# A change to a kernel

A Trainium2 kernel in Tile. Each change is traced through the code before it is run; then its result is given, and at the end why.

## The reference

~~~python
import math
import jax, jax.numpy as jnp
from jax import lax
import numpy as np
D_MODEL = 2048
BATCH = 1
SEQ = 256
DEPTH = 1
MLA_HEADS = 8
QK_NOPE = 128
QK_ROPE = 64
V_HEAD = 128
Q_LORA = 512
KV_LORA = 512
ROPE_THETA = 10000.0
SWA_Q_HEADS = 16
SWA_KV_HEADS = 2
SWA_GROUP = SWA_Q_HEADS // SWA_KV_HEADS
SWA_HEAD_DIM = 64
WINDOW = 128
BLOCK = 128
REL_BUCKETS = 32
REL_MAX_DIST = 128
MLP_HIDDEN = 4 * D_MODEL
EPS = 1e-6
MLA_WIDTH = MLA_HEADS * V_HEAD
SWA_WIDTH = SWA_Q_HEADS * SWA_HEAD_DIM
MIX_WIDTH = MLA_WIDTH + SWA_WIDTH
SWA_KV_WIDTH = SWA_KV_HEADS * SWA_HEAD_DIM
IN_WIDTH = Q_LORA + KV_LORA + QK_ROPE + SWA_WIDTH + 2 * SWA_KV_WIDTH
IN_SPLIT_POINTS = (
    Q_LORA,
    Q_LORA + KV_LORA,
    Q_LORA + KV_LORA + QK_ROPE,
    Q_LORA + KV_LORA + QK_ROPE + SWA_WIDTH,
    Q_LORA + KV_LORA + QK_ROPE + SWA_WIDTH + SWA_KV_WIDTH,
)
kernel_name = "hymba_mla_swa_sink_t5_relu2"
def rms_norm(x, g):
    xf = x.astype(jnp.float32)
    xf = xf * lax.rsqrt(jnp.mean(xf * xf, axis=-1, keepdims=True) + EPS)
    return (xf * g.astype(jnp.float32)).astype(x.dtype)
def rope_angles(positions):
    inv = 1.0 / (ROPE_THETA ** (jnp.arange(0, QK_ROPE, 2, dtype=jnp.float32) / QK_ROPE))
    ang = positions.astype(jnp.float32)[..., None] * inv
    return jnp.cos(ang), jnp.sin(ang)
def apply_rope(x, cos, sin):
    xf = x.astype(jnp.float32)
    x1, x2 = xf[..., : QK_ROPE // 2], xf[..., QK_ROPE // 2:]
    out = jnp.concatenate([x1 * cos - x2 * sin, x2 * cos + x1 * sin], axis=-1)
    return out.astype(x.dtype)
def t5_bucket(dist):
    n = jnp.maximum(dist, 0)
    max_exact = REL_BUCKETS // 2
    n_safe = jnp.maximum(n, 1).astype(jnp.float32)
    large = max_exact + (jnp.log(n_safe / max_exact) / math.log(REL_MAX_DIST / max_exact)
                         * (REL_BUCKETS - max_exact)).astype(jnp.int32)
    large = jnp.minimum(large, REL_BUCKETS - 1)
    return jnp.where(n < max_exact, n, large)
def mla_attention(c_q, c_kv, k_rope_raw, cos, sin, q_a_norm, w_q_b, kv_a_norm, w_kv_b):
    B, S, _ = c_q.shape
    nb = S // BLOCK
    q = (rms_norm(c_q, q_a_norm) @ w_q_b).reshape(B, S, MLA_HEADS, QK_NOPE + QK_ROPE)
    q_nope = q[..., :QK_NOPE]
    q_rope = apply_rope(q[..., QK_NOPE:], cos[:, :, None, :], sin[:, :, None, :])
    k_rope = apply_rope(k_rope_raw, cos, sin)
    kv = (rms_norm(c_kv, kv_a_norm) @ w_kv_b).reshape(B, S, MLA_HEADS, QK_NOPE + V_HEAD)
    k_nope, v = kv[..., :QK_NOPE], kv[..., QK_NOPE:]
    qn_blocks = q_nope.reshape(B, nb, BLOCK, MLA_HEADS, QK_NOPE).transpose(1, 0, 2, 3, 4)
    qr_blocks = q_rope.reshape(B, nb, BLOCK, MLA_HEADS, QK_ROPE).transpose(1, 0, 2, 3, 4)
    key_idx = jnp.arange(S)
    scale = (QK_NOPE + QK_ROPE) ** -0.5
    def block_fn(args):
        qn, qr, blk = args
        s = (jnp.einsum('bqhd,bkhd->bhqk', qn, k_nope)
             + jnp.einsum('bqhr,bkr->bhqk', qr, k_rope)).astype(jnp.float32) * scale
        q_idx = blk * BLOCK + jnp.arange(BLOCK)
        causal = key_idx[None, :] <= q_idx[:, None]
        s = jnp.where(causal, s, -jnp.inf)
        p = jax.nn.softmax(s, axis=-1).astype(v.dtype)
        return jnp.einsum('bhqk,bkhd->bqhd', p, v)
    out = lax.map(block_fn, (qn_blocks, qr_blocks, jnp.arange(nb)))
    return out.transpose(1, 0, 2, 3, 4).reshape(B, S, MLA_WIDTH)
def _band(t):
    prev = jnp.concatenate([jnp.zeros_like(t[:, :1]), t[:, :-1]], axis=1)
    return jnp.concatenate([prev, t], axis=2)
def swa_sink_attention(q, k, v, positions, rel_bias, sinks):
    B, S, _ = q.shape
    nb = S // BLOCK
    q = q.reshape(B, nb, BLOCK, SWA_KV_HEADS, SWA_GROUP, SWA_HEAD_DIM)
    k_band = _band(k.reshape(B, nb, BLOCK, SWA_KV_HEADS, SWA_HEAD_DIM))
    v_band = _band(v.reshape(B, nb, BLOCK, SWA_KV_HEADS, SWA_HEAD_DIM))
    pos = positions.reshape(B, nb, BLOCK)
    pos_band = _band(pos)
    s = jnp.einsum('bnqhgd,bnkhd->bnhgqk', q, k_band).astype(jnp.float32) * (SWA_HEAD_DIM ** -0.5)
    bucket = t5_bucket(pos[:, :, :, None] - pos_band[:, :, None, :])
    bias = rel_bias.astype(jnp.float32)[bucket]
    bias = bias.reshape(B, nb, BLOCK, 2 * BLOCK, SWA_KV_HEADS, SWA_GROUP).transpose(0, 1, 4, 5, 2, 3)
    s = s + bias
    qi = jnp.arange(BLOCK)[:, None] + BLOCK
    kj = jnp.arange(2 * BLOCK)[None, :]
    d = qi - kj
    in_window = (d >= 0) & (d < WINDOW)
    key_global = jnp.arange(nb)[:, None, None] * BLOCK + kj[None] - BLOCK
    valid = in_window[None] & (key_global >= 0)
    s = jnp.where(valid[None, :, None, None], s, -jnp.inf)
    sink = sinks.astype(jnp.float32).reshape(SWA_KV_HEADS, SWA_GROUP)[None, None, :, :, None, None]
    m = jnp.maximum(jnp.max(s, axis=-1, keepdims=True), sink)
    e = jnp.exp(s - m)
    p = e / (jnp.sum(e, axis=-1, keepdims=True) + jnp.exp(sink - m))
    out = jnp.einsum('bnhgqk,bnkhd->bnqhgd', p.astype(v_band.dtype), v_band)
    return out.reshape(B, S, SWA_WIDTH)
def setup_inputs(seed: int = 0) -> dict:
    key = jax.random.key(seed)
    ks = jax.random.split(key, 16)
    f32 = jnp.float32
    def w(k, shape, fan_in):
        return jax.random.normal(k, shape, f32) * (fan_in ** -0.5)
    def gain(k, shape):
        return 1.0 + 0.05 * jax.random.normal(k, shape, f32)
    x = jax.random.normal(ks[0], (BATCH, SEQ, D_MODEL), f32)
    offset = jax.random.randint(ks[1], (BATCH, 1), 0, 1024, dtype=jnp.int32)
    positions = offset + jnp.arange(SEQ, dtype=jnp.int32)[None, :]
    return {
        "x": x,
        "positions": positions,
        "rel_bias": 0.5 * jax.random.normal(ks[2], (REL_BUCKETS, SWA_Q_HEADS), f32),
        "attn_norm": gain(ks[3], (DEPTH, D_MODEL)),
        "w_in": w(ks[4], (DEPTH, D_MODEL, IN_WIDTH), D_MODEL),
        "q_a_norm": gain(ks[5], (DEPTH, Q_LORA)),
        "w_q_b": w(ks[6], (DEPTH, Q_LORA, MLA_HEADS * (QK_NOPE + QK_ROPE)), Q_LORA),
        "kv_a_norm": gain(ks[7], (DEPTH, KV_LORA)),
        "w_kv_b": w(ks[8], (DEPTH, KV_LORA, MLA_HEADS * (QK_NOPE + V_HEAD)), KV_LORA),
        "sinks": 0.5 * jax.random.normal(ks[9], (DEPTH, SWA_Q_HEADS), f32),
        "w_out": w(ks[10], (DEPTH, MIX_WIDTH, D_MODEL), MIX_WIDTH),
        "mlp_norm": gain(ks[11], (DEPTH, D_MODEL)),
        "w_up": w(ks[12], (DEPTH, D_MODEL, MLP_HIDDEN), D_MODEL),
        "w_down": w(ks[13], (DEPTH, MLP_HIDDEN, D_MODEL), MLP_HIDDEN),
        "final_norm": gain(ks[14], (D_MODEL,)),
    }
def reference(x, positions, rel_bias, attn_norm, w_in, q_a_norm, w_q_b, kv_a_norm, w_kv_b,
              sinks, w_out, mlp_norm, w_up, w_down, final_norm):
    h = x
    cos, sin = rope_angles(positions)
    for l in range(DEPTH):
        a = rms_norm(h, attn_norm[l])
        proj = a @ w_in[l]
        c_q, c_kv, k_rope, q_s, k_s, v_s = jnp.split(proj, IN_SPLIT_POINTS, axis=-1)
        y_mla = mla_attention(c_q, c_kv, k_rope, cos, sin,
                              q_a_norm[l], w_q_b[l], kv_a_norm[l], w_kv_b[l])
        y_swa = swa_sink_attention(q_s, k_s, v_s, positions, rel_bias, sinks[l])
        h = h + jnp.concatenate([y_mla, y_swa], axis=-1) @ w_out[l]
        m = rms_norm(h, mlp_norm[l])
        h = h + jnp.square(jax.nn.relu(m @ w_up[l])) @ w_down[l]
    return rms_norm(h, final_norm)
_drawn_inputs = setup_inputs
def setup_inputs(seed=0):
    import zlib
    import numpy as np
    out = dict(_drawn_inputs(seed))
    spreads = {}
    factors = {'attn_norm': 3.331, 'q_a_norm': 8.0, 'kv_a_norm': 6.024, 'sinks': 25.35, 'mlp_norm': 3.975}
    for name, (base, spread) in spreads.items():
        noise = np.random.default_rng([zlib.crc32(name.encode()), seed]).standard_normal(out[name].shape)
        drawn = base * np.exp(spread * noise) if base else spread * noise
        out[name] = __import__('jax').numpy.asarray(drawn.astype(out[name].dtype))
    for name, factor in factors.items():
        out[name] = (out[name] * factor).astype(out[name].dtype)
    return out
~~~

## The kernel

This version passes the check below. Parts that the changes do not touch are left out, as marked.

~~~python
import math
from contextlib import ExitStack
import concourse.bass as bass
import concourse.tile as tile
from concourse import bass_utils, mybir
from concourse.masks import make_identity
from concourse._compat import with_exitstack
F32 = mybir.dt.float32
F32R = mybir.dt.float32r
U8 = mybir.dt.uint8
I32 = mybir.dt.int32
AF = mybir.ActivationFunctionType
ALU = mybir.AluOpType
P = 128
S = 256
D = 2048
KC = D // P
NH_MLA = 8
NH_SWA = 16
LORA = 512
LC = LORA // P
HID = 8192
NQ = 4
QC = HID // NQ // P
EPS = 1e-6
NEG = -1e30
MAGIC = 12582912.0
WH = 1024
def _split_two_pi(bits=6, n=6):
    parts = []
    rest = 2.0 * math.pi
    for _ in range(n - 1):
        e = math.floor(math.log2(abs(rest)))
        q = 2.0 ** (e - bits + 1)
        v = round(rest / q) * q
        parts.append(v)
        rest -= v
    parts.append(rest)
    return parts
# ... lines 40 to 58 left out
):
    nc = tc.nc
    cpool = ctx.enter_context(tc.tile_pool(name="const", bufs=1))
    wpool = ctx.enter_context(tc.tile_pool(name="wpool", bufs=4))
    big = ctx.enter_context(tc.tile_pool(name="big", bufs=1))
    work = ctx.enter_context(tc.tile_pool(name="work", bufs=2))
    psd = ctx.enter_context(tc.tile_pool(name="psd", bufs=4, space=bass.MemoryType.PSUM))
    pss = ctx.enter_context(tc.tile_pool(name="pss", bufs=2, space=bass.MemoryType.PSUM))
    pst = ctx.enter_context(tc.tile_pool(name="pst", bufs=2, space=bass.MemoryType.PSUM))
    def dense_ps(name):
        return psd.tile([P, 512], F32, tag="d", name=name)
    def score_ps(name):
        return pss.tile([P, 512], F32, tag="s", name=name)
    def misc_ps(name):
        return pst.tile([P, 512], F32, tag="t", name=name)
    h = big.tile([P, KC, S], F32, tag="h", name="h")
    xs = big.tile([P, KC, 2 * S], F32R, tag="A", name="xs")
    g_sb = cpool.tile([P, 136], F32, name="g_sb")
    c_sb = cpool.tile([P, 4], F32, name="c_sb")
    G_ATTN, G_Q, G_KV, G_MLP, G_FIN = 0, 16, 20, 24, 40
    warm = cpool.tile([P, 1], F32, name="warm")
# ... lines 80 to 82 left out
    def load_part(src, n, name):
        raw = wpool.tile([P, WH], F32, tag="raw", name=f"raw_{name}")
        hi = wpool.tile([P, WH], F32R, tag="whi", name=f"hi_{name}")
        lo = wpool.tile([P, WH], F32R, tag="wlo", name=f"lo_{name}")
        nc.sync.dma_start(raw[:, :n], src)
        nc.scalar.copy(hi[:, :n], raw[:, :n])
        nc.vector.tensor_tensor(lo[:, :n], raw[:, :n], hi.bitcast(F32)[:, :n], op=ALU.subtract)
        return hi, lo
    def load_block(src, name):
        return [load_part(src[:, i * WH:(i + 1) * WH], WH, f"{name}_{i}") for i in range(2)]
    def mm_chunk(ps, w, col, act, k, first, last):
        hi, lo = w[col // WH]
        col = col % WH
        nc.tensor.matmul(ps[:, 0:2 * S], lhsT=hi[:, col:col + P], rhs=act(k, 0, 2 * S),
                         start=first, stop=False)
        nc.tensor.matmul(ps[:, S:2 * S], lhsT=lo[:, col:col + P], rhs=act(k, 0, S),
                         start=False, stop=last)
    def mm_tile(name, w, off, act, ks):
        ps = dense_ps(name)
        n = len(ks)
        for i, k in enumerate(ks):
            mm_chunk(ps, w, off + i * P, act, k, i == 0, i == n - 1)
        return ps
    def view(t):
        return lambda k, a, b: t[:, k, a:b]
    def evac_sum(ps, name):
        t = work.tile([P, S], F32, tag="evt", name=f"t_{name}", bufs=3)
        nc.scalar.copy(t, ps[:, S:2 * S])
        return t
    def split_scaled(dst, src, gcol):
        nc.scalar.activation(dst[:, 0:S], src, AF.Copy, scale=gcol)
        nc.vector.scalar_tensor_tensor(dst[:, S:2 * S], src, gcol, dst.bitcast(F32)[:, 0:S],
                                       op0=ALU.mult, op1=ALU.subtract)
    def split(dst, src):
        nc.scalar.copy(dst[:, 0:S], src)
        nc.vector.tensor_tensor(dst[:, S:2 * S], src, dst.bitcast(F32)[:, 0:S], op=ALU.subtract)
    def tmp1(name):
        return work.tile([P, S], F32, tag="t1", name=name, bufs=5)
    def rot(shape, dt, name):
        return work.tile(shape, dt, tag="rot", name=name, bufs=4)
    ident = cpool.tile([P, P], F32, name="ident")
    make_identity(nc, ident)
    ones = cpool.tile([P, P], F32, name="ones")
    nc.gpsimd.memset(ones, 1.0)
    mask_own = cpool.tile([P, P], F32, name="mask_own")
    nc.gpsimd.affine_select(out=mask_own, in_=ones, pattern=[[-1, P]], compare_op=ALU.is_ge,
                            fill=0.0, base=0, channel_multiplier=1)
    mask_ownT = cpool.tile([P, P], F32, name="mask_ownT")
    nc.gpsimd.affine_select(out=mask_ownT, in_=ones, pattern=[[1, P]], compare_op=ALU.is_ge,
                            fill=0.0, base=0, channel_multiplier=-1)
    mask_prevT = cpool.tile([P, P], F32, name="mask_prevT")
    nc.gpsimd.affine_select(out=mask_prevT, in_=ones, pattern=[[-1, P]], compare_op=ALU.is_gt,
                            fill=0.0, base=0, channel_multiplier=1)
    causal = cpool.tile([P, 3 * P], F32, name="causal")
# ... lines 137 to 144 left out
    nsink = cpool.tile([P, NH_SWA], F32, name="nsink")
    pos_sb = work.tile([P, 2 + S], I32, tag="pos", name="pos_sb", bufs=1)
# ... lines 147 to 149 left out
    def square_sum(acc, src, first, name, eng=nc.gpsimd):
        if first:
            nc.scalar.activation(acc, src, AF.Square)
        else:
            sq = work.tile([P, S], F32, tag="sq", name=f"sq_{name}", bufs=2)
            nc.scalar.activation(sq, src, AF.Square)
            eng.tensor_tensor(acc, acc, sq, op=ALU.add)
    def new_acc(name):
        return work.tile([P, S], F32, tag="acc", name=f"acc_{name}", bufs=2)
    def token_sums(acc_row, name):
        ps = misc_ps(f"ts_{name}")
        for b in range(2):
            nc.tensor.matmul(ps[:, b:b + 1], lhsT=acc_row[:, b * P:(b + 1) * P],
                             rhs=ones[:, 0:1], start=True, stop=True)
        return ps
    def small(name, w=2):
        return work.tile([P, w], F32, tag=f"sm_{name}", name=name, bufs=1)
    def rsqrt_small(v, name):
        s = small(f"sq_{name}")
        nc.scalar.activation(s, v, AF.Sqrt)
        y = small(f"y_{name}")
        nc.vector.reciprocal(y, s)
        t = small(f"nt_{name}")
        nc.vector.tensor_tensor(t, y, y, op=ALU.mult)
        nc.vector.scalar_tensor_tensor(t, t, -0.5, v, op0=ALU.mult, op1=ALU.mult)
        nc.vector.scalar_tensor_tensor(y, t, 1.5, y, op0=ALU.add, op1=ALU.mult)
        return y
    def bcast_ps(v, name):
        ps = misc_ps(f"bc_{name}")
        for b in range(2):
            dg = work.tile([P, P], F32, tag="diag", name=f"dg_{name}_{b}", bufs=2)
            nc.vector.tensor_scalar(dg, ident, v[:, b:b + 1], None, op0=ALU.mult)
            nc.tensor.matmul(ps[:, b * P:(b + 1) * P], lhsT=ones, rhs=dg, start=True, stop=True)
        return ps
    def mean_eps(acc_row, n, name):
        ps = token_sums(acc_row, name)
        v = small(f"ms_{name}")
        nc.vector.tensor_scalar(v, ps[:, 0:2], 1.0 / n, EPS, op0=ALU.mult, op1=ALU.add)
        return v
    n_i = rot([P, 3, P], I32, "n_i")
    n_f = rot([P, 3, P], F32, "n_f")
# ... lines 191 to 208 left out
    stats = big.tile([P, 12, S], F32, tag="B", name="stats")
    accx = stats[:, 0:4, :]
    def x_squares(i):
        xi = h[:, 4 * i:4 * i + 4, :]
        if i == 0:
            nc.scalar.activation(accx, xi, AF.Square)
        else:
            sqx = stats[:, 4 + 4 * (i % 2):8 + 4 * (i % 2), :]
            nc.scalar.activation(sqx, xi, AF.Square)
            nc.gpsimd.tensor_tensor(accx, accx, sqx, op=ALU.add)
    GROUPS = ((0, 1), (1, 1)) + tuple((c, 2) for c in range(2, KC, 2))
# ... lines 220 to 234 left out
    rel_hi = cpool.tile([P, 64], F32R, name="rel_hi")
    rel_lo = cpool.tile([P, 64], F32R, name="rel_lo")
# ... lines 237 to 239 left out
    lanes = [work.tile([P, 4096], U8, tag="e4", name=f"lanes{i}", bufs=2) for i in range(2)]
# ... lines 241 to 248 left out
    rstd_x = cpool.tile([P, S], F32, name="rstd_x")
    nc.vector.tensor_copy(rstd_x, rx_ps[:, 0:S])
    rstd_x8 = cpool.tile([P, S], F32, name="rstd_x8")
    nc.vector.tensor_scalar(rstd_x8, rx_ps[:, 0:S], 0.125, None, op0=ALU.mult)
    bias = big.tile([P, 2, NH_SWA, P], F32, tag="C", name="bias")
    biasT = big.tile([64, 2, 16, P], F32, tag="B", name="biasT")
# ... lines 255 to 268 left out
    def bias_load():
        for i in range(2):
            for qh in range(2):
                nc.gpsimd.dma_start(bias[qh * 64:(qh + 1) * 64, i, :, :],
                                    scratch2[2 * i + qh].rearrange("h q c -> q h c"))
            if i == 0:
                nc.gpsimd.affine_select(out=bias[:, 0, :, :], in_=bias[:, 0, :, :],
                                        pattern=[[0, NH_SWA], [-1, P]], compare_op=ALU.is_ge,
                                        fill=NEG, base=0, channel_multiplier=1)
    def sum_evac(dst, ps, name):
        t = evac_sum(ps, name)
        nc.vector.tensor_tensor(dst, ps[:, 0:S], t, op=ALU.add)
    def scaled_evac(dst, ps, rstd, name):
        t = evac_sum(ps, name)
        nc.vector.tensor_tensor(t, ps[:, 0:S], t, op=ALU.add)
        nc.vector.tensor_tensor(dst, t, rstd, op=ALU.mult)
    q_sb = {}
    lo_h, hi_h = slice(0, 64), slice(64, 128)
    kk = cpool.tile([P, 2, 2, S], F32R, name="kk")
    kt = tmp1("kt")
    vT = tmp1("vT")
    for t in range(2):
        q_sb[t] = work.tile([P, S], F32, tag="q_s", name=f"q_s{t}", bufs=8)
    first = ((kt, rstd_x), (vT, rstd_x), (q_sb[0], rstd_x8), (q_sb[1], rstd_x8))
    for j, (dst, rs) in enumerate(first):
        scaled_evac(dst, ps0[j], rs, f"in0_{j}")
    for kv, src in ((0, lo_h), (1, hi_h)):
# ... lines 296 to 298 left out
        for dst in (src, other):
            nc.vector.tensor_tensor(kk[dst, kv, 1, :], kt[src, :], kk.bitcast(F32)[src, kv, 0, :],
                                    op=ALU.subtract)
    v_sc = cpool.tile([P, 2, 2, 2, P], F32, name="v_sc")
# ... lines 303 to 309 left out
    def q_tile(t, ps):
        q = work.tile([P, S], F32, tag="q_s", name=f"q_s{t}", bufs=8)
        scaled_evac(q, ps, rstd_x8, f"q{t}")
        q_sb[t] = q
    y_s = {}
    pair_state = {}
    def swa_scores(t):
        kv = t // 4
        qv = q_sb[t]
        qs = work.tile([P, 2, S], F32R, tag="qs", name=f"qs{t}", bufs=2)
        for j, src in ((0, lo_h), (1, hi_h)):
            nc.scalar.copy(qs[src, j, :], qv[src, :])
        for j, src, dst in ((0, lo_h, hi_h), (1, hi_h, lo_h)):
# ... lines 323 to 333 left out
        st = rot([P, 2, 2, P], F32, f"st{t}")
# ... lines 335 to 343 left out
        nm = work.tile([P, 4], F32, tag="nm", name=f"nm{t}", bufs=2)
        nc.vector.tensor_reduce(nm, st.rearrange("p j i c -> p (j i) c"), op=ALU.max,
                                axis=mybir.AxisListType.X, negate=True)
        ns = nsink[:, hs].unsqueeze(2).broadcast_to([P, 2, 2])
        nm3 = nm.rearrange("p (j i) -> p j i", j=2)
        nc.vector.tensor_tensor(nm3, nm3, ns, op=ALU.min)
        es = work.tile([P, 4], F32, tag="es", name=f"es{t}", bufs=2)
        es3 = es.rearrange("p (j i) -> p j i", j=2)
        nc.vector.tensor_tensor(es3, nm3, ns, op=ALU.subtract)
        nc.scalar.activation(es, es, AF.Exp)
        l = work.tile([P, 4], F32, tag="l", name=f"l{t}", bufs=2)
        for j in range(2):
            for i in range(2):
                k = 2 * j + i
                nc.scalar.activation(st[:, j, i, :], st[:, j, i, :], AF.Exp,
                                     bias=nm[:, k:k + 1], accum_out=l[:, k:k + 1])
        nc.vector.tensor_tensor(l, l, es, op=ALU.add)
        nc.vector.reciprocal(l, l)
        for k in range(4):
            nc.vector.tensor_scalar(st[:, k // 2, k % 2, :], st[:, k // 2, k % 2, :],
                                    l[:, k:k + 1], None, op0=ALU.mult)
        pair_state[t] = st
    def swa_pv(t):
        st = pair_state.pop(t)
        tp = misc_ps(f"tp{t}")
        for k in range(4):
            nc.tensor.transpose(tp[:, k * P:(k + 1) * P], st[:, k // 2, k % 2, :], ident)
        tpv = tp.rearrange("p (j i c) -> p j i c", j=2, i=2)
        pt = rot([P, 2, 3, P], F32, f"pt{t}")
        nc.scalar.copy(pt[:, :, 0, :], tpv[:, :, 0, :])
        for w, m in ((1, mask_prevT), (2, mask_ownT)):
            nc.vector.tensor_tensor(pt[:, :, w, :], tpv[:, :, 1, :],
                                    m.unsqueeze(1).broadcast_to([P, 2, P]), op=ALU.mult)
        yp = misc_ps(f"yp{t}")
        for j in range(2):
            nc.tensor.matmul(yp[:, 0:S], lhsT=v_sc[:, 0, t // 4, j, :],
                             rhs=pt[:, j, 0:2, :].rearrange("p i c -> p (i c)"),
                             start=(j == 0), stop=False)
        for j in range(2):
            nc.tensor.matmul(yp[:, P:S], lhsT=v_sc[:, 1, t // 4, j, :], rhs=pt[:, j, 2, :],
                             start=False, stop=(j == 1))
        y_evac(NH_MLA + t, yp)
    ys = {}
    def y_evac(k, yp):
        half = 1 if k >= NH_MLA else 0
        if half not in ys:
            ys[half] = big.tile([P, 8, 2 * S], F32R, tag="B" if half else "C", name=f"ys{half}")
        split(ys[half][:, k % 8, :], yp[:, 0:S])
    acc_c = {}
    craw = {}
    def c_tile(which, i, ps):
        if i == 0:
            acc_c[which] = new_acc(which)
        scaled_evac(craw[which][:, i, :], ps, rstd_x, f"{which}{i}")
        square_sum(acc_c[which], craw[which][:, i, :], i == 0, f"{which}{i}")
    def c_norm(which, gbase, scale, dst):
        v = mean_eps(acc_c[which], LORA, which)
        y = rsqrt_small(v, which)
        if scale != 1.0:
            nc.vector.tensor_scalar(y, y, scale, None, op0=ALU.mult)
        ps = bcast_ps(y, which)
        for i in range(LC):
            cn = tmp1(f"cn_{which}{i}")
            nc.vector.scalar_tensor_tensor(cn, craw[which][:, i, :],
                                           g_sb[:, gbase + i:gbase + i + 1], ps[:, 0:S],
                                           op0=ALU.mult, op1=ALU.mult)
            split(dst[:, i, :], cn)
    sin_t = cpool.tile([P, S], F32, name="sin_t")
    cos_t = cpool.tile([P, S], F32, name="cos_t")
    def rope_tables():
# ... lines 414 to 420 left out
        for c in parts:
            nc.vector.scalar_tensor_tensor(ang, kf, -c, ang, op0=ALU.mult, op1=ALU.add)
        LIM = 3.1415925
        nc.vector.tensor_scalar(ang, ang, LIM, -LIM, op0=ALU.min, op1=ALU.max)
        nc.scalar.activation(sin_t, ang, AF.Sin)
        nc.scalar.activation(cos_t, ang, AF.Sin, scale=0.5)
        nc.vector.tensor_tensor(cos_t, cos_t, cos_t, op=ALU.mult)
        nc.vector.tensor_scalar(cos_t, cos_t, -2.0, 1.0, op0=ALU.mult, op1=ALU.add)
        nc.vector.tensor_scalar(sin_t, sin_t, c_sb[:, 2:3], None, op0=ALU.mult)
    def rope(dst, src, name):
        t = tmp1(f"rt_{name}")
        for o in range(0, P, 32):
            nc.scalar.copy(t[o:o + 32, :], src[o ^ 32:(o ^ 32) + 32, :])
        nc.vector.tensor_tensor(t, t, sin_t, op=ALU.mult)
        nc.gpsimd.tensor_tensor(dst, src, cos_t, op=ALU.mult)
        nc.gpsimd.tensor_tensor(dst, dst, t, op=ALU.add)
    krT = cpool.tile([P, 2, S], F32, name="krT")
    nc.gpsimd.memset(krT, 0.0)
    swa_sched = {}
    for t in range(8):
        swa_sched.setdefault(10 + t, []).append((swa_scores, t))
        swa_sched.setdefault(13 + t, []).append((swa_pv, t))
    craw["kv"] = work.tile([P, LC, S], F32, tag="e4", name="c_kv", bufs=2)
    ckvn = work.tile([P, LC, 2 * S], F32R, tag="ckvn", name="ckvn", bufs=1)
    for i in range(15):
        if i < 4:
            bias_block(i)
        if i == 3:
            bias_load()
        if i == 6:
            rope_tables()
        w = load_block(w_in[i], f"in{i}")
        ps = mm_tile(f"in{i}", w, 0, xsv, list(range(KC)))
        if i < 6:
            q_tile(2 + i, ps)
        elif i < 10:
            c_tile("kv", i - 6, ps)
        elif i < 14:
            if i == 10:
                craw["q"] = work.tile([P, LC, S], F32, tag="e4", name="c_q", bufs=2)
            c_tile("q", i - 10, ps)
        else:
            kr = tmp1("kr")
            scaled_evac(kr, ps, rstd_x, "kr")
            krr = tmp1("krr")
            rope(krr, kr, "kr")
            nc.vector.tensor_copy(krT[0:64, 0, :], krr[0:64, :])
            nc.vector.tensor_copy(krT[64:128, 1, :], krr[64:128, :])
        for f, a in swa_sched.get(i + 4, []):
            f(a)
        if i == 11:
            c_norm("kv", G_KV, 1.0, ckvn)
        if i == 14:
            cqn = big.tile([P, LC, 2 * S], F32R, tag="C", name="cqn")
            c_norm("q", G_Q, (128 + 64) ** -0.5, cqn)
    def swa_flush(idx):
        for f, a in swa_sched.get(idx, []):
            f(a)
    mla = big.tile([P, 28, S], F32, tag="A", name="mla")
    KN, QN, QR, VV = 0, 8, 16, 20
    kvv = view(ckvn)
    cqv = view(cqn)
    for b in range(2):
        w = load_block(w_kn[b], f"kn{b}")
        for j in range(4):
            ps = mm_tile(f"kn{b}_{j}", w, j * 512, kvv, list(range(LC)))
# ... lines 487 to 489 left out
    for b in range(2):
        w = load_block(w_v[b], f"v{b}")
        for tb in range(2):
            ps = dense_ps(f"v{b}_{tb}")
            for k in range(LC):
                hi, lo = w[k // 2]
                cs = slice((k % 2) * 512, (k % 2) * 512 + 512)
                th = ckvn[:, k, tb * P:(tb + 1) * P]
                tl = ckvn[:, k, S + tb * P:S + (tb + 1) * P]
                nc.tensor.matmul(ps, lhsT=th, rhs=hi[:, cs], start=(k == 0), stop=False)
                nc.tensor.matmul(ps, lhsT=th, rhs=lo[:, cs], start=False, stop=False)
                nc.tensor.matmul(ps, lhsT=tl, rhs=hi[:, cs], start=False, stop=(k == LC - 1))
            if tb == 1:
                swa_flush(21 + b)
            nc.scalar.copy(mla[:, VV + 4 * tb + 2 * b:VV + 4 * tb + 2 * b + 2, :],
                           ps.rearrange("p (a c) -> p a c", a=2))
    mstate = {}
    def mla_scores(hd):
        sp = score_ps(f"ms{hd}")
        for sl, nk in ((0, P), (1, S)):
            o = sp[:, 0:P] if sl == 0 else sp[:, P:3 * P]
            qs = slice(sl * P, (sl + 1) * P)
            nc.tensor.matmul(o, lhsT=mla[:, QN + hd, qs], rhs=mla[:, KN + hd, 0:nk],
                             start=True, stop=False)
            nc.tensor.matmul(o, lhsT=mla[:, QR + hd // 2, qs], rhs=krT[:, hd % 2, 0:nk],
                             start=False, stop=True)
        st = rot([P, 3 * P], F32, f"mst{hd}")
        nc.vector.tensor_tensor(st, sp[:, 0:3 * P], causal, op=ALU.add)
        nm = work.tile([P, 2], F32, tag="mnm", name=f"mnm{hd}", bufs=2)
        nc.vector.tensor_reduce(nm[:, 0:1], st[:, 0:P], op=ALU.max, axis=mybir.AxisListType.X,
                                negate=True)
        nc.vector.tensor_reduce(nm[:, 1:2], st[:, P:], op=ALU.max, axis=mybir.AxisListType.X,
                                negate=True)
        l = work.tile([P, 2], F32, tag="ml", name=f"ml{hd}", bufs=2)
        for i, sl in enumerate((slice(0, P), slice(P, 3 * P))):
            nc.scalar.activation(st[:, sl], st[:, sl], AF.Exp, bias=nm[:, i:i + 1],
                                 accum_out=l[:, i:i + 1])
        nc.vector.reciprocal(l, l)
        for i, sl in enumerate((slice(0, P), slice(P, 3 * P))):
            nc.vector.tensor_scalar(st[:, sl], st[:, sl], l[:, i:i + 1], None, op0=ALU.mult)
        mstate[hd] = st
    def mla_pv(hd):
        st = mstate.pop(hd)
        tp = misc_ps(f"mtp{hd}")
        for k in range(3):
            nc.tensor.transpose(tp[:, k * P:(k + 1) * P], st[:, k * P:(k + 1) * P], ident)
        pt = rot([P, 3 * P], F32, f"mpt{hd}")
        nc.scalar.copy(pt, tp[:, 0:3 * P])
        yp = misc_ps(f"myp{hd}")
        def vap(tb):
            r = VV + 4 * tb + hd // 2
            return mla[:, r, (hd % 2) * P:(hd % 2) * P + P]
        nc.tensor.matmul(yp[:, 0:S], lhsT=vap(0), rhs=pt[:, 0:S], start=True, stop=False)
        nc.tensor.matmul(yp[:, P:S], lhsT=vap(1), rhs=pt[:, S:], start=False, stop=True)
        y_evac(hd, yp)
    for b in range(3):
        w = load_block(w_q_b[b], f"qb{b}")
        for j in range(4):
            ps = mm_tile(f"qb{b}_{j}", w, j * 512, cqv, list(range(LC)))
            if b == 0:
                rp = tmp1(f"qrr{j}")
                sum_evac(rp, ps, f"qr{j}")
                rope(mla[:, QR + j, :], rp, f"qr{j}")
            else:
                sum_evac(mla[:, QN + 4 * (b - 1) + j, :], ps, f"qn{b}_{j}")
    def residual(ps, mt):
        nc.vector.tensor_tensor(h[:, mt, :], ps[:, 0:S], h[:, mt, :], op=ALU.add)
        nc.vector.tensor_tensor(h[:, mt, :], ps[:, S:2 * S], h[:, mt, :], op=ALU.add)
    accm = new_acc("m")
    ms_box = []
    for half in range(2):
        for b in range(8):
            w = load_block(w_out[half, b], f"wo{half}_{b}")
            for j in range(2):
                mt = 2 * b + j
                ps = mm_tile(f"wo{half}_{mt}", w, j * 1024, view(ys[1 - half]), list(range(8)))
                residual(ps, mt)
                if half == 0:
                    if mt % 2 == 0:
                        mla_scores(mt // 2)
                        if mt > 0:
                            mla_pv(mt // 2 - 1)
                    elif mt == 15:
                        mla_pv(7)
                else:
                    if not ms_box:
                        ms_box.append(big.tile([P, KC, 2 * S], F32R, tag="A", name="ms"))
                    square_sum(accm, h[:, mt, :], mt == 0, f"m{mt}")
                    split_scaled(ms_box[0][:, mt, :], h[:, mt, :], g_sb[:, G_MLP + mt:G_MLP + mt + 1])
    msv = view(ms_box[0])
    dsm = cpool.tile([P, 2], F32, name="dsm")
    acch = new_acc("h")
    fin = None
    for qd in range(NQ):
        us = [big.tile([P, 8, 2 * S], F32R, tag=tg, name=f"us{tg}{qd}") for tg in ("B", "C")]
        def usv(k, a, b, us=us):
            return us[k // 8][:, k % 8, a:b]
        for j in range(QC):
            w = load_block(w_up[qd * QC + j], f"up{qd}_{j}")
            ps = mm_tile(f"up{qd}_{j}", w, 0, msv, list(range(KC)))
            t = evac_sum(ps, f"up{qd}_{j}")
            nc.vector.tensor_tensor(t, ps[:, 0:S], t, op=ALU.add)
            u = tmp1(f"u{qd}_{j}")
            nc.vector.scalar_tensor_tensor(u, t, 0.0, t, op0=ALU.max, op1=ALU.mult)
            split(us[j // 8][:, j % 8, :], u)
            if qd == 0 and j == 2:
                v = mean_eps(accm, D, "m")
                nc.vector.tensor_copy(dsm, v)
                dps = bcast_ps(v, "m")
                dm = tmp1("dm")
                nc.vector.tensor_copy(dm, dps[:, 0:S])
            if qd == 0 and 4 <= j < 8:
                k = 4 * (j - 4)
                nc.gpsimd.tensor_tensor(h[:, k:k + 4, :], h[:, k:k + 4, :],
                                        dm.unsqueeze(1).broadcast_to([P, 4, S]), op=ALU.mult)
        for mt in range(KC):
            w = load_block(w_down[qd, mt], f"dn{qd}_{mt}")
            ps = mm_tile(f"dn{qd}_{mt}", w, 0, usv, list(range(QC)))
            residual(ps, mt)
            if qd == NQ - 1:
                if fin is None:
                    fin = big.tile([P, 2, KC, P], F32, tag="A", name="fin")
                if mt < KC - 1:
                    square_sum(acch, h[:, mt, :], mt == 0, f"f{mt}", nc.vector)
                else:
                    sql = work.tile([P, S], F32, tag="sq", name="sq_last", bufs=2)
                    nc.vector.tensor_tensor(sql, h[:, mt, :], h[:, mt, :], op=ALU.mult)
                if mt == 1:
                    nc.scalar.activation(warm, acch[:, 0:1], AF.Sqrt)
                nc.scalar.activation(fin[:, :, mt, :],
                                     h[:, mt, :].rearrange("p (b c) -> p b c", b=2), AF.Copy,
                                     scale=g_sb[:, G_FIN + mt:G_FIN + mt + 1])
    e2 = small("e2")
    nc.vector.tensor_tensor(e2, dsm, dsm, op=ALU.mult)
    nc.vector.tensor_scalar(e2, e2, EPS, None, op0=ALU.mult)
    tps = misc_ps("ts_f")
    for b in range(2):
        for i, a in enumerate((acch, sql)):
            nc.tensor.matmul(tps[:, b:b + 1], lhsT=a[:, b * P:(b + 1) * P], rhs=ones[:, 0:1],
                             start=(i == 0), stop=(i == 1))
    vf = small("vf")
    nc.vector.scalar_tensor_tensor(vf, tps[:, 0:2], 1.0 / D, e2, op0=ALU.mult, op1=ALU.add)
    yf = rsqrt_small(vf, "f")
    for b in range(2):
        dg = work.tile([P, P], F32, tag="diag", name=f"dg_f{b}", bufs=2)
        if b == 0:
            nc.vector.tensor_scalar(dg, ident, yf[:, 0:1], None, op0=ALU.mult)
        else:
            nc.scalar.activation(dg, ident, AF.Copy, scale=yf[:, 1:2])
        fps = misc_ps(f"f{b}")
        nc.tensor.matmul(fps[:, 0:P], lhsT=ones, rhs=dg, start=True, stop=True)
        for k in range(0, KC, 4):
            nc.vector.tensor_tensor(fin[:, b, k:k + 4, :], fin[:, b, k:k + 4, :],
                                    fps[:, 0:P].unsqueeze(1).broadcast_to([P, 4, P]), op=ALU.mult)
            eng = nc.sync if (k // 4) % 2 == 0 else nc.scalar
            eng.dma_start(out[:, b, k:k + 4, :], fin[:, b, k:k + 4, :])
def _layout(inputs):
    import numpy as np
    a = {k: np.asarray(v) for k, v in inputs.items()}
    def blocks(w, cols):
        kc = w.shape[0] // P
        return w[:, cols].reshape(kc, P, len(cols)).transpose(1, 0, 2).reshape(P, kc * len(cols))
    r = np.arange
    x = a["x"][0]
    xT = np.ascontiguousarray(x.T.reshape(KC, P, S).transpose(1, 0, 2))
    gains = np.concatenate(
        [v.reshape(-1, P).T for v in (a["attn_norm"][0], a["q_a_norm"][0], a["kv_a_norm"][0],
                                      a["mlp_norm"][0], a["final_norm"])], axis=1)
    rel = np.zeros((P, 64), a["rel_bias"].dtype)
    for g in range(4):
        rel[g * 32:(g + 1) * 32, g * 16:(g + 1) * 16] = a["rel_bias"]
    params = np.concatenate([gains, rel, np.broadcast_to(a["sinks"], (P, NH_SWA))], axis=1)
    pos = a["positions"]
    pos = np.concatenate([pos.reshape(2, P).T, np.broadcast_to(pos, (P, S))], axis=1)
    inv = (np.float32(1.0) / np.power(10000.0, np.arange(0, 64, 2) / 64.0).astype(np.float32))
    lane = r(P)
    consts = np.stack([lane % 32, inv[lane % 32], np.where(lane % 64 < 32, -1.0, 1.0),
                       np.zeros(P)], axis=1).astype(np.float32)
    w_in = a["w_in"][0]
    o_ckv, o_kr, o_q, o_k, o_v = 512, 1024, 1088, 2112, 2240
    ks = o_k + r(128)
    vs = o_v + r(128)
    qs = [o_q + t * P + r(P) for t in range(8)]
    w_in0 = blocks(w_in, np.concatenate([ks, vs, qs[0], qs[1]]))
    tiles = qs[2:] + [o_ckv + i * P + r(P) for i in range(4)] + [i * P + r(P) for i in range(4)]
    tiles.append(np.concatenate([o_kr + r(64), o_kr + r(64)]))
    w_in_b = np.stack([blocks(w_in, c) for c in tiles])
    wq = a["w_q_b"][0]
    rope = [np.concatenate([(2 * j + e) * 192 + 128 + r(64) for e in range(2)]) for j in range(4)]
    nope = [hd * 192 + r(128) for hd in range(8)]
    qt = [blocks(wq, c) for c in rope + nope]
    w_q = np.stack([np.concatenate(qt[4 * b:4 * b + 4], axis=1) for b in range(3)])
    wkv = a["w_kv_b"][0]
    kt = [blocks(wkv, hd * 256 + r(128)) for hd in range(8)]
    w_kn = np.stack([np.concatenate(kt[4 * b:4 * b + 4], axis=1) for b in range(2)])
    w_v = np.stack([blocks(wkv, np.concatenate([hd * 256 + 128 + r(128)
                                                for hd in range(4 * b, 4 * b + 4)]))
                    for b in range(2)])
    wo = a["w_out"][0]
    halves = []
    for rows in (1024 + r(1024), r(1024)):
        wh = wo[rows]
        mt = [blocks(wh, i * P + r(P)) for i in range(KC)]
        halves.append(np.stack([np.concatenate(mt[2 * b:2 * b + 2], axis=1) for b in range(8)]))
    w_out = np.stack(halves)
    w_up = np.ascontiguousarray(
        a["w_up"][0].reshape(KC, P, HID // P, P).transpose(2, 1, 0, 3)).reshape(HID // P, P, 2048)
    w_down = np.ascontiguousarray(
        a["w_down"][0].reshape(NQ, QC, P, KC, P).transpose(0, 3, 2, 1, 4)).reshape(NQ, KC, P, 2048)
    return {
        "xT": xT, "positions": pos, "params": params, "consts": consts, "w_in0": w_in0, "w_in": w_in_b, "w_q_b": w_q,
        "w_kn": w_kn, "w_v": w_v, "w_out": w_out, "w_up": w_up, "w_down": w_down,
    }
def build(arrays_in):
    import numpy as _np
    import concourse.bacc as _bacc
    import concourse.tile as _tile
    from concourse import mybir as _mybir
    nc = _bacc.Bacc("TRN2", target_bir_lowering=False, num_devices=1)
    arrays, args = {}, []
    for name, a in arrays_in.items():
        a = _np.ascontiguousarray(a)
        arrays[f"in_{name}_dram"] = a
        args.append(nc.dram_tensor(f"in_{name}_dram", a.shape, _mybir.dt.from_np(a.dtype),
                                   kind="ExternalInput").ap())
    args.append(nc.dram_tensor("bucket_scratch", (2, P, P), U8, kind="Internal").ap())
    args.append(nc.dram_tensor("bias_scratch", (4, NH_SWA, 64, P), F32, kind="Internal").ap())
    args.append(nc.dram_tensor("out_0_dram", (P, 2, KC, P), F32, kind="ExternalOutput").ap())
    with _tile.TileContext(nc) as tc:
        kernel_body(tc, *args)
    return nc, arrays
def kernel(**inputs):
    import numpy as _np
    from concourse.bass_utils import run_bass_kernel_spmd as _run
    nc, arrays = build(_layout(inputs))
    r = _run(nc, [arrays], core_ids=[0])
    o = r.results[0]["out_0_dram"]
    return _np.ascontiguousarray(o.transpose(1, 3, 2, 0).reshape(1, S, D))
~~~

## The check

Each version is built for the chip and then run in the instruction-level simulator with its race detector on. The run must end, and the outputs must be finite and agree with the reference within bounds. A version can fail by a data race, a semaphore race, a deadlock, NaN or inf, wrong values, a read of memory that it has not written, or a refusal by the build. The simulator fills memory that was never written with NaN and refuses most reads of bytes that still belong to an earlier tile. Tile gives a tile its slot at its first write; tiles of one tag take their slots in the order in which the code first writes them, while other ready work may be reordered; a deadlock over slots is found when the kernel is built. The race detector takes semaphore waits and drains, with what follows from them, as order. Queue order serves between TensorE's matmuls and transposes, except in the row-tile case below; on another engine it does not order a compute instruction's write after an earlier compute instruction's read, whatever the distance. It also counts as data races, when nothing orders them, two engines on one PSUM bank and 32-partition quadrant, reads included; two matmuls from different row tiles of one tiling mode into one bank and quadrant; and two Pool instructions in which different Q7 cores both read or both write the same 16 partitions, the cores being counted from each operand's start partition. A wait on an engine's compute instruction covers its earlier compute instructions. Most reads of SBUF or PSUM bytes last written under another tensor's name are refused, padding included.

## Change 1, to the kernel above

~~~diff
--- before.py
+++ after.py
@@ -164,12 +164,12 @@
         return ps
     def small(name, w=2):
         return work.tile([P, w], F32, tag=f"sm_{name}", name=name, bufs=1)
-    def rsqrt_small(v, name):
-        s = small(f"sq_{name}")
+    def rsqrt_small(v, name, n=2):
+        s = small(f"sq_{name}", n)
         nc.scalar.activation(s, v, AF.Sqrt)
-        y = small(f"y_{name}")
+        y = small(f"y_{name}", n)
         nc.vector.reciprocal(y, s)
-        t = small(f"nt_{name}")
+        t = small(f"nt_{name}", n)
         nc.vector.tensor_tensor(t, y, y, op=ALU.mult)
         nc.vector.scalar_tensor_tensor(t, t, -0.5, v, op0=ALU.mult, op1=ALU.mult)
         nc.vector.scalar_tensor_tensor(y, t, 1.5, y, op0=ALU.add, op1=ALU.mult)
@@ -360,8 +360,8 @@
         nc.vector.tensor_tensor(l, l, es, op=ALU.add)
         nc.vector.reciprocal(l, l)
         for k in range(4):
-            nc.vector.tensor_scalar(st[:, k // 2, k % 2, :], st[:, k // 2, k % 2, :],
-                                    l[:, k:k + 1], None, op0=ALU.mult)
+            sk = st[:, k // 2, k % 2, :]
+            nc.scalar.activation(sk, sk, AF.Copy, scale=l[:, k:k + 1])
         pair_state[t] = st
     def swa_pv(t):
         st = pair_state.pop(t)
@@ -434,12 +434,11 @@
         nc.vector.tensor_tensor(t, t, sin_t, op=ALU.mult)
         nc.gpsimd.tensor_tensor(dst, src, cos_t, op=ALU.mult)
         nc.gpsimd.tensor_tensor(dst, dst, t, op=ALU.add)
-    krT = cpool.tile([P, 2, S], F32, name="krT")
-    nc.gpsimd.memset(krT, 0.0)
+    krk = cpool.tile([P, 2, S], F32R, name="krk")
     swa_sched = {}
     for t in range(8):
         swa_sched.setdefault(10 + t, []).append((swa_scores, t))
-        swa_sched.setdefault(13 + t, []).append((swa_pv, t))
+        swa_sched.setdefault(12 + t, []).append((swa_pv, t))
     craw["kv"] = work.tile([P, LC, S], F32, tag="e4", name="c_kv", bufs=2)
     ckvn = work.tile([P, LC, 2 * S], F32R, tag="ckvn", name="ckvn", bufs=1)
     for i in range(15):
@@ -464,8 +463,8 @@
             scaled_evac(kr, ps, rstd_x, "kr")
             krr = tmp1("krr")
             rope(krr, kr, "kr")
-            nc.vector.tensor_copy(krT[0:64, 0, :], krr[0:64, :])
-            nc.vector.tensor_copy(krT[64:128, 1, :], krr[64:128, :])
+            nc.scalar.copy(krk[:, 1, :], krr)
+            nc.vector.tensor_tensor(krk[:, 0, :], krr, krk.bitcast(F32)[:, 1, :], op=ALU.subtract)
         for f, a in swa_sched.get(i + 4, []):
             f(a)
         if i == 11:
@@ -504,17 +503,41 @@
             nc.scalar.copy(mla[:, VV + 4 * tb + 2 * b:VV + 4 * tb + 2 * b + 2, :],
                            ps.rearrange("p (a c) -> p a c", a=2))
     mstate = {}
+    qr_state = {}
+    qk_state = {}
+    def mla_split(hd):
+        qk = work.tile([P, 2, 2, S], F32R, tag="e4", name=f"qk{hd}", bufs=2)
+        for i, row in enumerate((QN + hd, KN + hd)):
+            nc.scalar.copy(qk[:, i, 1, :], mla[:, row, :])
+            nc.gpsimd.tensor_tensor(qk[:, i, 0, :], mla[:, row, :], qk.bitcast(F32)[:, i, 1, :],
+                                    op=ALU.subtract)
+        qk_state[hd] = qk
+        if hd % 2 == 0:
+            qv = mla[:, QR + hd // 2, :]
+            qr = work.tile([P, 2, S], F32R, tag="qs", name=f"qr{hd}", bufs=2)
+            for j, src in ((0, lo_h), (1, hi_h)):
+                nc.scalar.copy(qr[src, j, :], qv[src, :])
+            for j, src, dst in ((0, lo_h, hi_h), (1, hi_h, lo_h)):
+                nc.gpsimd.tensor_tensor(qr[dst, j, :], qv[src, :], qr.bitcast(F32)[src, j, :],
+                                        op=ALU.subtract)
+            qr_state[hd // 2] = qr
     def mla_scores(hd):
+        qk = qk_state.pop(hd)
+        qr = qr_state[hd // 2][:, hd % 2, :]
+        q_lo, q_hi = qk[:, 0, 0, :], qk[:, 0, 1, :]
+        k_lo, k_hi = qk[:, 1, 0, :], qk[:, 1, 1, :]
         sp = score_ps(f"ms{hd}")
-        for sl, nk in ((0, P), (1, S)):
-            o = sp[:, 0:P] if sl == 0 else sp[:, P:3 * P]
-            qs = slice(sl * P, (sl + 1) * P)
-            nc.tensor.matmul(o, lhsT=mla[:, QN + hd, qs], rhs=mla[:, KN + hd, 0:nk],
-                             start=True, stop=False)
-            nc.tensor.matmul(o, lhsT=mla[:, QR + hd // 2, qs], rhs=krT[:, hd % 2, 0:nk],
-                             start=False, stop=True)
+        b0, b1 = slice(0, P), slice(P, S)
+        o = sp[:, 0:S].rearrange("p (w c) -> p w c", w=2)
+        nc.tensor.matmul(o, lhsT=q_hi[:, b0], rhs=qk[:, 1, :, b0], start=True, stop=False)
+        nc.tensor.matmul(o, lhsT=qr[:, b0], rhs=krk[:, :, b0], start=False, stop=False)
+        nc.tensor.matmul(sp[:, P:S], lhsT=q_lo[:, b0], rhs=k_hi[:, b0], start=False, stop=True)
+        for i, (q, k) in enumerate(((q_hi, k_hi), (q_hi, k_lo), (q_lo, k_hi),
+                                    (qr, krk[:, 1, :]), (qr, krk[:, 0, :]))):
+            nc.tensor.matmul(sp[:, S:2 * S], lhsT=q[:, b1], rhs=k, start=(i == 0), stop=(i == 4))
         st = rot([P, 3 * P], F32, f"mst{hd}")
-        nc.vector.tensor_tensor(st, sp[:, 0:3 * P], causal, op=ALU.add)
+        nc.vector.tensor_tensor(st, sp[:, P:2 * S], causal, op=ALU.add)
+        nc.vector.tensor_tensor(st[:, 0:P], sp[:, 0:P], st[:, 0:P], op=ALU.add)
         nm = work.tile([P, 2], F32, tag="mnm", name=f"mnm{hd}", bufs=2)
         nc.vector.tensor_reduce(nm[:, 0:1], st[:, 0:P], op=ALU.max, axis=mybir.AxisListType.X,
                                 negate=True)
@@ -552,6 +575,7 @@
                 rope(mla[:, QR + j, :], rp, f"qr{j}")
             else:
                 sum_evac(mla[:, QN + 4 * (b - 1) + j, :], ps, f"qn{b}_{j}")
+    mla_split(0)
     def residual(ps, mt):
         nc.vector.tensor_tensor(h[:, mt, :], ps[:, 0:S], h[:, mt, :], op=ALU.add)
         nc.vector.tensor_tensor(h[:, mt, :], ps[:, S:2 * S], h[:, mt, :], op=ALU.add)
@@ -565,12 +589,10 @@
                 ps = mm_tile(f"wo{half}_{mt}", w, j * 1024, view(ys[1 - half]), list(range(8)))
                 residual(ps, mt)
                 if half == 0:
-                    if mt % 2 == 0:
-                        mla_scores(mt // 2)
-                        if mt > 0:
-                            mla_pv(mt // 2 - 1)
-                    elif mt == 15:
-                        mla_pv(7)
+                    for o, f in ((-4, mla_split), (0, mla_scores), (2, mla_pv)):
+                        for hd in range(8):
+                            if mt == min(15, max(0, 2 * hd + o)) and (f != mla_split or hd > 0):
+                                f(hd)
                 else:
                     if not ms_box:
                         ms_box.append(big.tile([P, KC, 2 * S], F32R, tag="A", name="ms"))
@@ -602,47 +624,78 @@
                 k = 4 * (j - 4)
                 nc.gpsimd.tensor_tensor(h[:, k:k + 4, :], h[:, k:k + 4, :],
                                         dm.unsqueeze(1).broadcast_to([P, 4, S]), op=ALU.mult)
-        for mt in range(KC):
+        tail = KC - 2 if qd == NQ - 1 else KC
+        for mt in range(tail):
             w = load_block(w_down[qd, mt], f"dn{qd}_{mt}")
             ps = mm_tile(f"dn{qd}_{mt}", w, 0, usv, list(range(QC)))
             residual(ps, mt)
             if qd == NQ - 1:
                 if fin is None:
-                    fin = big.tile([P, 2, KC, P], F32, tag="A", name="fin")
-                if mt < KC - 1:
-                    square_sum(acch, h[:, mt, :], mt == 0, f"f{mt}", nc.vector)
-                else:
-                    sql = work.tile([P, S], F32, tag="sq", name="sq_last", bufs=2)
-                    nc.vector.tensor_tensor(sql, h[:, mt, :], h[:, mt, :], op=ALU.mult)
+                    fin = big.tile([P, 2, 2, KC, P], F32, tag="A", name="fin")
+                square_sum(acch, h[:, mt, :], mt == 0, f"f{mt}", nc.vector)
                 if mt == 1:
                     nc.scalar.activation(warm, acch[:, 0:1], AF.Sqrt)
-                nc.scalar.activation(fin[:, :, mt, :],
+                nc.scalar.activation(fin[:, 0, :, mt, :],
                                      h[:, mt, :].rearrange("p (b c) -> p b c", b=2), AF.Copy,
                                      scale=g_sb[:, G_FIN + mt:G_FIN + mt + 1])
+    last = [(mt, load_block(w_down[NQ - 1, mt], f"dn{NQ - 1}_{mt}"), dense_ps(f"dn{NQ - 1}_{mt}"))
+            for mt in (KC - 2, KC - 1)]
+    def hi_pass(w, ps, b, k):
+        hi = w[k // 8][0]
+        x = us[k // 8][:, k % 8, :].rearrange("p (a b c) -> p a b c", a=2, b=2)
+        nc.tensor.matmul(ps[:, b * S:(b + 1) * S].rearrange("p (a c) -> p a c", a=2),
+                         lhsT=hi[:, (k % 8) * P:(k % 8 + 1) * P], rhs=x[:, :, b, :],
+                         start=(k == 0), stop=(k == QC - 1))
+    lps = misc_ps("dn_lo")
+    for i, (mt, w, ps) in enumerate(last):
+        o = lps[:, i * S:(i + 1) * S]
+        for k in range(QC):
+            nc.tensor.matmul(o, lhsT=w[k // 8][1][:, (k % 8) * P:(k % 8 + 1) * P],
+                             rhs=us[k // 8][:, k % 8, 0:S], start=(k == 0), stop=(k == QC - 1))
+        nc.vector.tensor_tensor(h[:, mt, :], o, h[:, mt, :], op=ALU.add)
     e2 = small("e2")
     nc.vector.tensor_tensor(e2, dsm, dsm, op=ALU.mult)
     nc.vector.tensor_scalar(e2, e2, EPS, None, op0=ALU.mult)
-    tps = misc_ps("ts_f")
+    scale = {}
+    def tail_sums(b):
+        bs = slice(b * P, (b + 1) * P)
+        sqs = [acch[:, bs]]
+        for mt, w, ps in last:
+            hb = h[:, mt, bs]
+            for a in range(2):
+                nc.vector.tensor_tensor(hb, ps[:, b * S + a * P:b * S + (a + 1) * P], hb,
+                                        op=ALU.add)
+            sq = work.tile([P, P], F32, tag="diag", name=f"sql_{mt}_{b}", bufs=2)
+            nc.vector.tensor_tensor(sq, hb, hb, op=ALU.mult)
+            nc.scalar.activation(fin[:, 0, b, mt, :], hb, AF.Copy,
+                                 scale=g_sb[:, G_FIN + mt:G_FIN + mt + 1])
+            sqs.append(sq)
+        tps = misc_ps(f"ts_f{b}")
+        for i, a in enumerate(sqs):
+            nc.tensor.matmul(tps[:, 0:1], lhsT=a, rhs=ones[:, 0:1],
+                             start=(i == 0), stop=(i == len(sqs) - 1))
+        vf = small(f"vf{b}", 1)
+        nc.vector.scalar_tensor_tensor(vf, tps[:, 0:1], 1.0 / D, e2[:, b:b + 1], op0=ALU.mult,
+                                       op1=ALU.add)
+        scale[b] = rsqrt_small(vf, f"f{b}", 1)
+    def finish(b, g):
+        tp = (dense_ps if g < 2 else score_ps)(f"fo{b}_{g}")
+        for i in range(4):
+            nc.tensor.transpose(tp[:, i * P:(i + 1) * P], fin[:, 0, b, 4 * g + i, :], ident)
+        o = fin[:, 1, b, 4 * g:4 * g + 4, :].rearrange("p k c -> p (k c)")
+        if b == 1 and g % 2 == 0:
+            nc.vector.tensor_scalar(o, tp, scale[b], None, op0=ALU.mult)
+        else:
+            nc.scalar.activation(o, tp, AF.Copy, scale=scale[b])
+        nc.sync.dma_start(out[b, :, g * 512:(g + 1) * 512], o)
     for b in range(2):
-        for i, a in enumerate((acch, sql)):
-            nc.tensor.matmul(tps[:, b:b + 1], lhsT=a[:, b * P:(b + 1) * P], rhs=ones[:, 0:1],
-                             start=(i == 0), stop=(i == 1))
-    vf = small("vf")
-    nc.vector.scalar_tensor_tensor(vf, tps[:, 0:2], 1.0 / D, e2, op0=ALU.mult, op1=ALU.add)
-    yf = rsqrt_small(vf, "f")
+        for mt, w, ps in last:
+            for k in range(QC):
+                hi_pass(w, ps, b, k)
+        tail_sums(b)
     for b in range(2):
-        dg = work.tile([P, P], F32, tag="diag", name=f"dg_f{b}", bufs=2)
-        if b == 0:
-            nc.vector.tensor_scalar(dg, ident, yf[:, 0:1], None, op0=ALU.mult)
-        else:
-            nc.scalar.activation(dg, ident, AF.Copy, scale=yf[:, 1:2])
-        fps = misc_ps(f"f{b}")
-        nc.tensor.matmul(fps[:, 0:P], lhsT=ones, rhs=dg, start=True, stop=True)
-        for k in range(0, KC, 4):
-            nc.vector.tensor_tensor(fin[:, b, k:k + 4, :], fin[:, b, k:k + 4, :],
-                                    fps[:, 0:P].unsqueeze(1).broadcast_to([P, 4, P]), op=ALU.mult)
-            eng = nc.sync if (k // 4) % 2 == 0 else nc.scalar
-            eng.dma_start(out[:, b, k:k + 4, :], fin[:, b, k:k + 4, :])
+        for g in range(4):
+            finish(b, g)
 def _layout(inputs):
     import numpy as np
     a = {k: np.asarray(v) for k, v in inputs.items()}
@@ -714,7 +767,7 @@
                                    kind="ExternalInput").ap())
     args.append(nc.dram_tensor("bucket_scratch", (2, P, P), U8, kind="Internal").ap())
     args.append(nc.dram_tensor("bias_scratch", (4, NH_SWA, 64, P), F32, kind="Internal").ap())
-    args.append(nc.dram_tensor("out_0_dram", (P, 2, KC, P), F32, kind="ExternalOutput").ap())
+    args.append(nc.dram_tensor("out_0_dram", (2, P, D), F32, kind="ExternalOutput").ap())
     with _tile.TileContext(nc) as tc:
         kernel_body(tc, *args)
     return nc, arrays
@@ -724,4 +777,4 @@
     nc, arrays = build(_layout(inputs))
     r = _run(nc, [arrays], core_ids=[0])
     o = r.results[0]["out_0_dram"]
-    return _np.ascontiguousarray(o.transpose(1, 3, 2, 0).reshape(1, S, D))
+    return _np.ascontiguousarray(o.reshape(1, S, D))
~~~

### Trace

**1. The diff in order.**
- `rsqrt_small` gains a width `n`, which sets the shapes of tags `sm_sq_*`, `sm_y_*`, `sm_nt_*`.
- `swa_scores`: the probability scaling moves from VectorE to ScalarE.
- `krT` (F32, zero padded) becomes `krk` (F32R, [P,2,256]: slot 1 hi, slot 0 lo). `swa_pv` moves from 13+t to 12+t.
- `mla_split` is new: `qk` in tag `e4`, `qr` in tag `qs`, ScalarE copies and Pool subtractions, some on half partitions.
- `mla_scores` uses hi/lo matmuls into one `s` bank.
- `mla_split(0)` runs before the out projection, and the half 0 schedule changes.
- Tail: the last two `w_down` tiles are held, `fin` becomes [P,2,2,16,128], and there are per-token-block sums, transposes and a new output layout.

**2. `swa_scores` scaling.** `nc.scalar.activation(sk, sk, AF.Copy, scale=l[:, k:k + 1])` has a [P,1] F32 scale. The Trainium skill's ScalarE page allows a per-partition scale pointer. `l` is finished by `nc.vector.reciprocal(l, l)`, a dependency Tile tracks. Closed.

**3. SWA schedule.** Index 12 holds [pv0, scores2]. At i=8 the tag `rot` (4 slots) sees st0, st1, pt0, st2. pt0 is read by its matmuls before more tiles are needed. The last pv has index 19. The old list had pv6 at 19 and pv7 at 20. Lines 487 to 489 are left out, but `ys[1]` rows 6 and 7 needed both, so 19 was flushed. `ys1` takes tag B at i=8, after `bias_block(3)`; its body is left out.

**4. `krk` values.** The `w_in` tile 14 duplicates the 64 rope columns, so both partition halves hold k_rope. `nc.scalar.copy(krk[:, 1, :], krr)` writes hi, and the VectorE subtraction writes lo in slot 0. Both are written before any score. For an even head, `qr[:,0]` has hi on 0-63 and lo on 64-127. Against `krk[:,1]` this gives hi·khi + lo·khi, and against `krk[:,0]` it gives the other two products. For odd heads the halves swap. The values are right without zero padding.

**5. Score bank.** The first matmul, `start=True`, writes columns 0-255: q_hi·k_lo in 0-127, q_hi·k_hi in 128-255. The rope matmul adds to both; `q_lo` adds to 128-255. The second group starts at column 256 and clears the bank's bits, but the first group is complete, and the PSUM page says only bits are cleared. `st = sp[:, P:2*S] + causal` covers 384 columns, then `sp[:, 0:P]` is added to block 0. Only q_lo·k_lo of the nope part is lost for either token block, which is far below the leading terms.

**6. Slots of `qk`.** Each is 2·2·256·4 = 4096 bytes, the size of `c_kv`. Before mt 0, qk0 is made. At mt 0, `max(0, 2*hd-4)` is 0 for hd 1 and 2, so qk1 and qk2 come before `mla_scores(0)`. Two slots for three tiles: a deadlock? qk2's first write needs qk0 released by `mla_scores(0)`, which depends on qk0, qr0, krk and an `s` bank, not on qk2. Ready work may pass it, and e4's write order stays 0,1,2. The middle trip mt=4 has split(4), scores(2), pv(1); qk4 waits for qk2, again read by an independent score. `qr` for hd 4 needs qr0, last read by scores(1) at mt 2. At mt 14: scores(7), pv(6); at mt 15: pv(7). No cycle.

**7. Pool instructions in `mla_split`.** With hd=0, the Pool list is:
- A0, A1: `nc.gpsimd.tensor_tensor(qk[:, i, 0, :], mla[:, row, :], ...)`, all operands on partitions 0-127. Core 4 reads and writes 64-79.
- B: `qr[hi_h, 0, :]` from `qv[lo_h]` and `qr[lo_h, 0]`. The output starts at 64, so, counted from the start partition, core 0 writes 64-79.
- C: `qr[lo_h, 1, :]` from the `hi_h` operands. Core 0 reads 64-79 and writes 0-15.

Is there an order between A1 and B? B needs the ScalarE copy `qr[lo_h, 0, :]`. That copy reads `mla` and writes a new `qr` slot; nothing makes it wait for A1. A1 writes `qk` and B writes `qr`, so no data dependency exists. Only the Pool queue stands between them, and the Trainium skill's GPSIMD page says consecutive Pool instructions are not a barrier between the Q7 cores. Cores 4 and 0 both write partitions 64-79, which the stated check counts as a race.

C and A0 of `mla_split(1)` are a second pair: core 0 and core 4 both read 64-79. A0 waits for the ScalarE copy into qk1, whose slot came from `c_q`, long finished. No wait on C is implied.

**8. Could this close?** The two accesses do not share bytes. If the detector wants shared bytes, the pair closes. The wording names the same 16 partitions and includes two reads, which could not conflict by bytes, so the partition reading is the natural one. Every printed Pool compute instruction of the earlier kernel starts at partition 0 over the full width; the part of `swa_scores` that could show a half-partition one is left out. Operand legality: both inputs of B start at 0, and the extents are 64.

**9. Tail weights and banks.** `last` loads two blocks, four parts, in four slots of each weight tag; none is requested later. Two `d` banks stay open. `lps`: two groups at columns 0-255 and 256-511, each complete before the next starts. `hi_pass` b=0 writes columns 0-255 as [x_hi b0, x_lo b0], b=1 writes 256-511. The b=1 start clears bits of a completed group. VectorE reads of b=0 share a bank with the b=1 writes, but Tile serialises same-bank engine pairs within a tensor.

**10. Tail sums.** `hb` gets `ps[:, b*S + a*P ...]` for both a, and the weight-lo part from `lps`. `acch` covers mt 0-13, and `sqs` adds tiles 14 and 15 in two `diag` slots, released by their matmuls. `scale[b]` is [P,1] by token, since the matmul output has tokens on partitions.

**11. Output.** `fin` has 2·2·16·128·4 = 32768 bytes, equal to tag A's 16·512·4. Slot 0 is written for mt 0-13 in the loop and 14, 15 in `tail_sums`, before `finish`. Transposes give token rows; 4g+i runs over features in order. `out[b, :, g*512...]` and the reshape give (1,256,2048). The six `finish` banks beyond `last` reuse released ones.

**12. Weighing.** Arithmetic, slots, PSUM groups and layout all close. One fault remains: half-partition Pool subtractions of `qr` next to full-width ones, with different cores on partitions 64-79 and no wait between. It is present on the natural order of every split with even `hd`, first in `mla_split(0)`. The doubt is whether the detector demands shared bytes. The forecast is a data race.

Verdict before the run: it fails with a data race (chance of passing: 42 in 100).

### Result

The version passed the check.

## Why change 1 passed

A near version gave wrong values:

~~~text
output 0 (1, 256, 2048): relative error 8.439e-01 (under 2e-2 is asked for); farthest at (0, 122, 1363): -2.4422643184661865 for 2.7968087196350098
~~~

From that version to this one:

~~~diff
--- before.py
+++ after.py
@@ -521,8 +521,8 @@
                 nc.gpsimd.tensor_tensor(qr[dst, j, :], qv[src, :], qr.bitcast(F32)[src, j, :],
                                         op=ALU.subtract)
-            qr_state[0] = qr
+            qr_state[hd // 2] = qr
     def mla_scores(hd):
         qk = qk_state.pop(hd)
-        qr = qr_state[0][:, hd % 2, :]
+        qr = qr_state[hd // 2][:, hd % 2, :]
         q_lo, q_hi = qk[:, 0, 0, :], qk[:, 0, 1, :]
         k_lo, k_hi = qk[:, 1, 0, :], qk[:, 1, 1, :]
~~~

The easiest place to break is the run-ahead of `mla_split`. With `(-4, mla_split), (0, mla_scores), (2, mla_pv)` and `min(15, max(0, 2 * hd + o))`, trip mt = 0 calls `mla_split(1)` and `mla_split(2)` before `mla_scores(0)`. An even head stores a new `qr`, so two pairs are live at once. `qr_state[hd // 2] = qr`, read back as `qr_state[hd // 2][:, hd % 2, :]`, keeps them apart, as `qk_state[hd]` does for `qk`. The tag `qs` has two slots for them.

The near version kept one key, `qr_state[0]`. Recounting: heads 0 and 1 read the rope queries of heads 2 and 3; heads 2 and 3 read those of 4 and 5; heads 4 and 5 read those of 6 and 7. Only heads 6 and 7 were right. Every such tile was written and live, and Tile orders whatever tile the Python names, so there was no race or stale read, only the message's relative error 8.439e-01. The deciding rule comes from the code: a Python dictionary gives the last value stored when the call is traced.

Why the Pool pairs raised nothing is not shown. Likely Tile emitted a wait between them; the printed lines do not establish it.

The trace in hindsight. Steps 7, 8 and 12 carried the wrong forecast. Step 7 stated that "Only the Pool queue stands between them". The core count was right and the hazard is real on trn2, but the lack of a data dependency was taken as proof that Tile emits no wait. Nothing printed showed that, and the pass settles nothing about the chip.

Step 6 listed the calls at mt = 0 and checked only the slots. It never asked which object `qr_state[hd // 2][:, hd % 2, :]` returns after `mla_split(2)`. Following the stores and lookups over the first trip would have shown both the risk and the key that closes it.

Step 11 counted "six `finish` banks". There are eight tiles: four from `dense_ps` and four from `score_ps`, over four and two slots. Two `d` slots are free at once, and the other two after `last` is read.

To carry over. When a change makes a producer run several heads ahead of its consumer through a Python dictionary, run the calls in trace order and check which object each lookup returns, besides counting slots. A missing data dependency alone does not show that Tile leaves two Pool instructions unordered.
